# A change to a kernel

A Trainium2 kernel in Tile. Each change is traced through the code before it is run; then its result is given, and at the end why.

## The inputs

From the reference program:

~~~python
D_MODEL = 1024
BATCH = 1
SEQ = 512
DEPTH = 1
CHUNK = 64
Q_BLOCK = 128
N_HEADS_A = 4
HEAD_DIM_A = 128
D_QK_A = 2 * N_HEADS_A * HEAD_DIM_A
D_V_A = 2 * N_HEADS_A * HEAD_DIM_A
D_CONV = D_MODEL
CONV_WIDTH = 3
N_BUCKETS = 32
MAX_DISTANCE = 128
N_GROUPS = 4
EXPERTS_PER_GROUP = 8
N_EXPERTS = N_GROUPS * EXPERTS_PER_GROUP
TOP_K = 2
D_EXPERT = 512
MOE_BLOCK = 512
LN_EPS = 1e-5
RMS_EPS = 1e-6
DEEPNORM_ALPHA = (2.0 * DEPTH) ** 0.25
DEEPNORM_BETA = (8.0 * DEPTH) ** -0.25
N_IN = 2 * D_QK_A + D_V_A + 3 * D_CONV + 2 * D_MODEL
SPLITS = (D_QK_A, 2 * D_QK_A, 2 * D_QK_A + D_V_A,
          2 * D_QK_A + D_V_A + D_CONV, 2 * D_QK_A + D_V_A + 2 * D_CONV,
          2 * D_QK_A + D_V_A + 3 * D_CONV, 2 * D_QK_A + D_V_A + 3 * D_CONV + D_MODEL)
kernel_name = 'hybrid_diffattn_shortconv_hiermoe_deepnorm'
~~~

The reference program's inputs, by name, type and shape:

~~~text
x: float32 [1, 512, 1024]
ln_in_g: float32 [1024]
ln_in_b: float32 [1024]
w_in: float32 [1, 1024, 8192]
b_gate: float32 [1, 2, 1024]
lambda_q: float32 [1, 2, 128]
lambda_k: float32 [1, 2, 128]
subln_g: float32 [1, 256]
rel_bias: float32 [32, 4]
conv_w: float32 [1, 3, 1, 1024]
w_a_proj: float32 [1, 1024, 1024]
w_b_proj: float32 [1, 1024, 1024]
w_o: float32 [1, 1024, 1024]
ln1_g: float32 [1, 1024]
ln1_b: float32 [1, 1024]
w_group: float32 [1, 1024, 4]
b_group: float32 [1, 4]
w_sub: float32 [1, 4, 1024, 8]
b_sub: float32 [1, 4, 8]
w_gate_e: float32 [1, 32, 1024, 512]
w_up_e: float32 [1, 32, 1024, 512]
w_down_e: float32 [1, 32, 512, 1024]
ln2_g: float32 [1, 1024]
ln2_b: float32 [1, 1024]
~~~

## The kernel

This version passes the check below. Parts that the changes do not touch are left out, as marked.

~~~python
from contextlib import ExitStack
import numpy as np
import concourse.bass as bass
import concourse.tile as tile
from concourse import mybir
from concourse._compat import with_exitstack
from concourse.masks import make_identity
F32 = mybir.dt.float32
F32R = mybir.dt.float32r
BF = mybir.dt.bfloat16
I32 = mybir.dt.int32
AF = mybir.ActivationFunctionType
OP = mybir.AluOpType
AX = mybir.AxisListType
PE, ACT, DVE = mybir.EngineType.PE, mybir.EngineType.Activation, mybir.EngineType.DVE
PSUM = bass.MemoryType.PSUM
DRAM = bass.MemoryType.DRAM
S, D = 512, 1024
NT = S // 128
KC = D // 128
H = 4
NE, DE = 32, 512
ALPHA = 2.0 ** 0.25
LAM_INIT = 0.8 - 0.6
SCALE = 128.0 ** -0.5
NEG = -1e30
# ... lines 27 to 32 stand in the diff
    ctx.enter_context(tc.manual_schedule())
    pages = ctx.enter_context(tc.tile_pool(name="pages", bufs=NPAGE))
    small = ctx.enter_context(tc.tile_pool(name="small", bufs=1))
    dram = ctx.enter_context(tc.tile_pool(name="dram", bufs=1, space=DRAM))
    mix = ExitStack()
    work = mix.enter_context(tc.tile_pool(name="work", bufs=2))
    def page(name, shape=(128, 2048), dt=F32):
        return pages.tile(list(shape), dt, name=name, tag="pg")
    class Late:
        def __init__(self, name, dt):
            self.name, self.dt, self.pages = name, dt, {}
        def at(self, k):
# ... lines 45 to 48 left out
    def rows_of(w):
        return w.rearrange("(k p) c -> p k c", p=128)
# ... lines 51 to 55 left out
        nc.vector.tensor_scalar(v, src, scale, eps, op0=OP.mult, op1=OP.add)
# ... lines 57 to 72 left out
        while gens and (until is None or until in gens):
            gens = [g for g in gens if next(g, "end") != "end"]
        return gens
    HALF = (slice(0, 512), slice(512, 1024))
    def norm_stats(t):
        st = work.tile([128, 4, 6], F32, name="ln_st")
# ... lines 79 to 92 left out
        steps = norm_steps(st)
        mv, rs = next(steps)
        for _ in range(lead):
# ... lines 96 to 103 left out
    early = mix.enter_context(tc.tile_pool(name="early", bufs=1))
    relb = early.tile([32, H], F32, name="relb")
    setup = page("setup")
    onehot = setup[0:32, 0:640]
# ... lines 108 to 116 left out
    ident = small.tile([128, 128], F32, name="ident")
    make_identity(nc, ident)
    ones = small.tile([128, 128], F32, name="ones")
    nc.gpsimd.memset(ones, 1.0)
    class Unit:
        def __init__(self, src, name):
            self.src, self.name = src, name
        def load(self):
            self.raw = page("raw_" + self.name, (128, KC, 256))
            nc.sync.dma_start(self.raw, self.src)
# ... lines 127 to 139 left out
    wa, wb, wo = rows_of(a["w_a_proj"][0]), rows_of(a["w_b_proj"][0]), rows_of(a["w_o"][0])
# ... lines 141 to 148 left out
    for j in range(4):
        units.append(Unit(wo[:, :, 256 * j:256 * j + 256], f"wo{j}"))
    NU = len(units)
    state = {"load": 0, "split": 0}
    def prep(load_to, split_to, *engs):
        while state["load"] < min(load_to, NU):
            units[state["load"]].load()
            state["load"] += 1
        while state["split"] < min(split_to, NU):
            units[state["split"]].split(*engs)
# ... lines 159 to 185 stand in the diff
    ps_mm = mix.enter_context(tc.tile_pool(name="ps_mm", bufs=3, space=PSUM))
    ps_lg = mix.enter_context(tc.tile_pool(name="ps_lg", bufs=2, space=PSUM))
    ps_tp = mix.enter_context(tc.tile_pool(name="ps_tp", bufs=2, space=PSUM))
    ps_pv = mix.enter_context(tc.tile_pool(name="ps_pv", bufs=1, space=PSUM))
    for j in range(3):
        units[j].load()
        nc.sync.dma_start(u(j + 1), x_rows[j + 1])
    state["load"] = 3
    UTH = [page(f"uth{i}", (128, 4, S), F32R) for i in range(2)]
# ... lines 195 to 199 left out
            ps = ps_tp.tile([128, 512], F32, name="tp")
# ... lines 201 to 208 left out
    def tok_group(unit, lh, ll, tt, dst):
        ps = ps_mm.tile([128, 512], F32, name="mm")
        o = ps[:, 0:256]
        sl = slice(tt * 128, (tt + 1) * 128)
# ... lines 213 to 231 left out
        steps = norm_steps(norm_stats(u(tt)))
# ... lines 233 to 240 left out
            ps = ps_lg.tile([128, 512], F32, name="lg")
# ... lines 242 to 309 left out
    ps = ps_tp.tile([128, 512], F32, name="tp")
# ... lines 311 to 314 left out
    ps = ps_tp.tile([128, 512], F32, name="tp")
    nc.tensor.matmul(ps[:, 0:1], ones[0:1, :], lam2[:, 3:4])
    nc.vector.tensor_copy(nlam, ps[:, 0:1])
    ps = ps_tp.tile([128, 512], F32, name="tp")
# ... lines 319 to 329 left out
        lg = [ps_lg.tile([128, 512], F32, name="lg") for _ in range(2)]
        sm = work.tile([128, 8], F32, name="sm", bufs=6)
# ... lines 332 to 349 left out
        ps = ps_tp.tile([128, 512], F32, name="tp")
        for kt in range(qb + 1):
            nc.tensor.transpose(ps[:, kt * 128:(kt + 1) * 128], P[:, 0, kt * 128:(kt + 1) * 128], ident)
        pt = att.tile([128, 512], F32, name="pt")
# ... lines 354 to 366 left out
        ps = ps_tp.tile([128, 512], F32, name="tp")
        sl = slice(qb * 128, (qb + 1) * 128)
# ... lines 369 to 396 left out
        ps = ps_mm.tile([128, 512], F32, name="mm")
        sl = slice(c * 128, (c + 1) * 128)
# ... lines 399 to 405 left out
    for tt in range(NT):
# ... lines 407 to 411 left out
    for tt in range(NT):
# ... lines 413 to 418 left out
        for kind in range(2):
# ... lines 420 to 443 left out
    while behind.run or behind.todo:
        behind.step()
    if dump:
        for i in range(2):
            dump("oth", OTH.pages[i].rearrange("p t c -> p (t c)").bitcast(F32), i)
    for j in range(4):
        for c in range(2):
            k = 2 * j + c
            col_group(units[ui], c, oth, otl, lambda o: nc.vector.tensor_mul(m(k), o, m(k)))
# ... lines 453 to 460 stand in the diff
                   allow_small_or_imprecise_dtypes=True)
    tri = early.tile([128, 128], BF, name="tri")
    onesb = early.tile([128, 128], BF, name="onesb")
# ... lines 464 to 492 stand in the diff
        def after_cc(c, o):
            nc.scalar.copy(T[:, c], o)
        def after_ch(c, o):
            k = 2 * j + c
            z, y = T[:, c], T[:, 2 + c]
            tap = lambda i: pcol[:, 16 + 8 * i + k:17 + 8 * i + k]
            nc.vector.tensor_mul(z, o, z)
            nc.scalar.activation(y, z, AF.Identity, scale=tap(2))
            nc.vector.scalar_tensor_tensor(y[:, 1:], z[:, :S - 1], tap(1), y[:, 1:],
# ... lines 502 to 547 left out
    def o_group(j, tt):
        dst = u(tt)[:, j * 256:(j + 1) * 256]
# ... lines 550 to 555 left out
    rows, gates = {}, {}
    def turn_x(tt):
        if tt % 2 == 0:
            XH.append(page(f"xh{tt}", (128, 2, D), F32R))
            XL.append(page(f"xl{tt}", (128, 2, D), F32R))
        x2 = u(tt)
        xt = att.tile([128, KC, 128], F32, name="xt", tag="p", bufs=3)
        for i in range(2):
            ps = ps_tp.tile([128, 512], F32, name="tp")
            for k in range(4):
                nc.tensor.transpose(ps[:, k * 128:(k + 1) * 128],
                                    x2[:, (i * 4 + k) * 128:(i * 4 + k + 1) * 128], ident)
            nc.scalar.copy(xt[:, 4 * i:4 * i + 4], ps.rearrange("p (k t) -> p k t", k=4))
# ... lines 569 to 576 stand in the diff
        ps = ps_pv.tile([128, 256], F32, name="pv")
        for k in range(KC):
            nc.tensor.matmul(ps[:, 0:36], xt[:, k, :], wr[:, k, :], start=(k == 0), stop=(k == KC - 1))
        rows[tt] = ps[:, 0:36]
    grouped = lambda ap: ap.rearrange("p (g s) -> p g s", g=4)
    def gate_steps(tt):
        L = work.tile([128, 36], F32, name="L", bufs=1)
        nc.vector.tensor_add(L, rows.pop(tt), rbias)
        yield
        w = work.tile([128, 16], F32, name="rw")
        col = lambda i: w[:, i:i + 1]
        t4 = work.tile([128, 4], F32, name="t4", bufs=1)
        no = work.tile([128, 4], F32, name="no", bufs=1)
        ms = work.tile([128, NE], F32, name="ms", bufs=1)
        ky = work.tile([128, NE], F32, name="ky", bufs=1)
        oh = [work.tile([128, NE], F32, name=f"oh{i}") for i in range(2)]
# ... lines 593 to 599 left out
        nc.vector.reduce_max(col(3), no, axis=AX.X)
# ... lines 601 to 605 left out
        for i in range(2):
# ... lines 607 to 614 left out
            if i == 0:
                nc.vector.scalar_tensor_tensor(ms, oh[0], 3 * NEG, ms, op0=OP.mult, op1=OP.add)
                yield
        nc.vector.tensor_add(MEM[:, tt, :], oh[0], oh[1])
        nc.vector.tensor_sub(col(8), col(5), col(4))
    def rank(tt):
        mem = MEM[:, tt, :]
        rk = ps_tp.tile([128, 512], F32, name="tp")
        for i in range(tt):
            nc.tensor.matmul(rk[:, 0:NE], onesb, MEM[:, i, :], start=(i == 0), stop=False)
# ... lines 625 to 634 stand in the diff
    def weight_steps(tt):
        w, oh = gates.pop(tt)
        col = lambda i: w[:, i:i + 1]
        g = experts.view(G[:, tt, :])
        nc.vector.scalar_tensor_tensor(col(10), col(9), 1.0, col(2), op0=OP.add, op1=OP.mult)
        yield
        nc.vector.reciprocal(col(11), col(10))
        yield
        nc.vector.tensor_mul(col(12), col(11), col(9))
        nc.vector.tensor_scalar(g, grouped(oh[0]), col(11), None, op0=OP.mult)
# ... lines 645 to 685 stand in the diff
        for j in range(4):
            if tt == 0 and j < 2:
                prep(NU, NU - 1 + j, nc.gpsimd)
# ... lines 689 to 780 stand in the diff
                nc.tensor.matmul(o, part(XH, tt)[:, sl], S_[:, tt], start=(tt == 0), stop=False)
# ... lines 782 to 1090 stand in the diff
    nb = work.tile([128, NT], F32, name="nb2", bufs=1)
    def sums(tt):
        banks[tt] = last_banks[2 * tt:2 * tt + 2]
        for h, ps in zip(HALF, banks[tt]):
            nc.tensor.matmul(ps, ident, u(tt)[:, h], start=True, stop=False)
# ... lines 1096 to 1105 stand in the diff
        yield
    def halves_on_vector(tt):
        return HALF if tt == NT - 1 else HALF[1:]
    def centre(tt):
        for h in halves_on_vector(tt):
            nc.vector.scalar_tensor_tensor(u(tt)[:, h], banks[tt][h.start // 512], mv[:, tt, 0:1], gb_2[:, 0, h],
                                           op0=OP.subtract, op1=OP.mult)
            yield
    def send(tt, h, eng=nc.sync):
# ... lines 1115 to 1140 left out
        for _ in range(4):
# ... lines 1142 to 1174 left out
~~~

## The check

Each version is built for the chip and then run in the instruction-level simulator with its race detector on. The run must end, and the outputs must be finite and agree with the reference within bounds. A version can fail by a data race, a semaphore race, a deadlock, NaN or inf, wrong values, a read of memory that it has not written, or a refusal by the build. The simulator fills memory that was never written with NaN and refuses most reads of bytes that still belong to an earlier tile. Tile gives a tile its slot at its first write; tiles of one tag take their slots in the order in which the code first writes them, while other ready work may be reordered; a deadlock over slots is found when the kernel is built. The race detector takes semaphore waits and drains, with what follows from them, as order. Queue order serves between TensorE's matmuls and transposes, except in the row-tile case below; on another engine it does not order a compute instruction's write after an earlier compute instruction's read, whatever the distance. It also counts as data races, when nothing orders them, two engines on one PSUM bank and 32-partition quadrant, reads included; two matmuls from different row tiles of one tiling mode into one bank and quadrant; and two Pool instructions in which different Q7 cores both read or both write the same 16 partitions, the cores being counted from each operand's start partition. A wait on an engine's compute instruction covers its earlier compute instructions. Most reads of SBUF or PSUM bytes last written under another tensor's name are refused, padding included.

## Change 1, to the kernel above

~~~diff
--- before.py
+++ after.py
@@ -27,6 +27,8 @@
 NPAGE = 22
 NDIFF = 640
 EARLY = 2
+NP = NE // 2
+AHEAD = 14
 @with_exitstack
 def block(ctx: ExitStack, tc, a, out, dump=None, stop=None):
     nc = tc.nc
@@ -159,27 +161,26 @@
             state["split"] += 1
     class Experts:
         def __init__(self):
-            self.free, self.next, self.tiles = 0, 0, {e: [] for e in range(NE)}
-            up = lambda n: a[n][0].rearrange("e (k p) f -> e p k f", p=128)
-            self.g, self.u, self.d = up("w_gate_e"), up("w_up_e"), up("w_down_e")
-            self.order = [(0, i) for i in range(4)]
-            for e in range(NE):
-                self.order += [(e + 1, i) for i in range(4) if e + 1 < NE] + [(e, 4), (e, 5)]
+            self.free, self.next, self.tiles = 0, 0, {}
+            two = "(h g s) (p k) f -> s h p g k f"
+            self.g, self.u = (a[n][0].rearrange(two, h=2, g=2, k=KC) for n in ("w_gate_e", "w_up_e"))
+            self.d = a["w_down_e"][0].rearrange("(h g s) (j p) c -> s h p j g c", h=2, g=2, p=128)
+            self.order = [(i, kind, n) for i in range(NP)
+                          for kind, n in [(c, n) for n in range(4) for c in "gu"] + [("d", n) for n in range(4)]]
         def load(self, more=0):
             self.free += more
-            while self.free and self.next < 6 * NE:
-                e, i = self.order[self.next]
-                if i < 4:
-                    t = page(f"we{e}_{i}", (128, 2, 2, DE))
-                    nc.sync.dma_start(t[:, :, 0], self.g[self.id(e), :, 2 * i:2 * i + 2])
-                    nc.sync.dma_start(t[:, :, 1], self.u[self.id(e), :, 2 * i:2 * i + 2])
+            while self.free and self.next < len(self.order):
+                i, kind, n = self.order[self.next]
+                src = getattr(self, kind)[i // 2, i % 2]
+                if kind == "d":
+                    t = page(f"w{kind}{i}_{n}", (128, 2, D))
+                    nc.sync.dma_start(t, src[:, n])
                 else:
-                    t = page(f"we{e}_{i}", (128, 2, D))
-                    nc.sync.dma_start(t, self.d[self.id(e), :, 2 * i - 8:2 * i - 6])
-                self.tiles[e].append(t)
+                    t = page(f"w{kind}{i}_{n}", (128, 2, 2, DE))
+                    nc.sync.dma_start(t, src[:, :, 2 * n:2 * n + 2])
+                self.tiles[i, kind, n] = t
                 self.next += 1
                 self.free -= 1
-        id = staticmethod(lambda e: e % 4 * 8 + e // 4)
         view = staticmethod(lambda ap: ap.rearrange("p (s g) -> p g s", g=4))
     experts = Experts()
     att = mix.enter_context(tc.tile_pool(name="att", bufs=2))
@@ -453,8 +454,8 @@
             if c == 0:
                 prep(ui + 3, ui + 2)
         ui += 1
-    iota1 = small.tile([128, 64], F32, name="iota1")
-    nc.gpsimd.iota(iota1, pattern=[[1, 64]], base=1, channel_multiplier=0,
+    iota1 = small.tile([128, 128], F32, name="iota1")
+    nc.gpsimd.iota(iota1, pattern=[[1, 128]], base=1, channel_multiplier=0,
                    allow_small_or_imprecise_dtypes=True)
     desc = small.tile([128, NE], F32, name="desc")
     nc.gpsimd.iota(desc, pattern=[[-1, NE]], base=NE, channel_multiplier=0,
@@ -464,29 +465,25 @@
     nc.gpsimd.memset(onesb, 1.0)
     nc.gpsimd.affine_select(out=tri, in_=onesb, pattern=[[1, 128]], compare_op=OP.is_gt, fill=0.0,
                             base=0, channel_multiplier=-1)
-    row = small.tile([128, 4], F32, name="row")
-    nc.gpsimd.iota(row[:, 0:1], pattern=[[0, 1]], base=0, channel_multiplier=1,
+    row1 = small.tile([128, 1], F32, name="row1")
+    nc.gpsimd.iota(row1, pattern=[[0, 1]], base=1, channel_multiplier=1,
                    allow_small_or_imprecise_dtypes=True)
-    slotc = small.tile([128, 4], F32, name="slotc")
-    slotd = small.tile([128, 4], F32, name="slotd")
-    for t, n in ((slotc, 4), (slotd, 2)):
-        for c in range(n):
-            r = t[:, c:c + 1]
-            nc.gpsimd.tensor_scalar(r, row[:, 0:1], 1.0 - 32 * c, None, op0=OP.add)
-            nc.gpsimd.tensor_scalar(row[:, 1:2], r, 1.0, 128.0, op0=OP.is_lt, op1=OP.mult)
-            nc.gpsimd.tensor_add(r, r, row[:, 1:2])
-            if n == 2:
-                nc.gpsimd.tensor_scalar(row[:, 1:2], r, 65.0, -64.0, op0=OP.is_ge, op1=OP.mult)
-                nc.gpsimd.tensor_add(r, r, row[:, 1:2])
-    nc.gpsimd.tensor_scalar(slotc, slotc, 64.0, None, op0=OP.add)
-    nc.gpsimd.tensor_copy(slotd[:, 2:4], slotd[:, 0:2])
+    pairs = small.tile([NP, NP], BF, name="pairs")
+    nc.gpsimd.tensor_copy(pairs, ident[0:NP, 0:NP])
+    expert_no = small.tile([128, NE], F32, name="expert_no")
+    nc.gpsimd.iota(expert_no, pattern=[[1, 8], [8, 4]], base=0, channel_multiplier=0,
+                   allow_small_or_imprecise_dtypes=True)
     XH, XL = [], []
     part = lambda t, tt: t[tt // 2][:, tt % 2, :]
     RK = small.tile([128, NT, NE], F32, name="rk")
     G = small.tile([128, NT, NE], F32, name="g")
+    GP = small.tile([128, NT, NP], F32, name="gp")
+    POS = small.tile([128, NT, NP], F32, name="pos")
+    POST = small.tile([NP, S], BF, name="post")
     MEM = early.tile([128, NT, NE], BF, name="mem")
-    RKT = small.tile([NE, S], BF, name="rkt")
-    CNT = small.tile([1, NE + 1], I32, name="cnt")
+    CNT = small.tile([128, NE], F32, name="cnt")
+    CAP = small.tile([128, NE], F32, name="cap")
+    SEL = small.tile([1, NP], I32, name="sel")
     czh, czl = Late("czh", F32R).at, Late("czl", F32R).at
     for j in range(4):
         T = page(f"conv{j}", (128, 4, S))
@@ -569,8 +566,10 @@
         rows[tt] = xt
     def parts_x(tt):
         x2 = u(tt)
-        nc.scalar.copy(part(XH, tt), x2)
-        nc.gpsimd.tensor_sub(part(XL, tt), x2, part(XH, tt).bitcast(F32))
+        xk = x2.rearrange("t (p k) -> t k p", k=KC)
+        h, l = (part(t, tt).rearrange("t (k p) -> t k p", k=KC) for t in (XH, XL))
+        nc.scalar.copy(h, xk)
+        nc.gpsimd.tensor_sub(l, xk, h.bitcast(F32))
         nc.gpsimd.tensor_scalar(x2, x2, ALPHA, None, op0=OP.mult)
     def logits(tt):
         xt = rows[tt]
@@ -625,10 +624,31 @@
         nc.tensor.matmul(rk[:, 0:NE], tri, mem, start=(tt == 0), stop=True)
         nc.vector.scalar_tensor_tensor(experts.view(RK[:, tt, :]), grouped(rk[:, 0:NE]), 1.0, grouped(mem),
                                        op0=OP.add, op1=OP.mult)
-    def rank_rows(tt):
-        ps = ps_tp.tile([128, 512], F32, name="tp")
-        nc.tensor.transpose(ps[0:NE, 0:128], RK[:, tt, :], ident)
-        nc.scalar.copy(RKT[:, tt * 128:(tt + 1) * 128], ps[0:NE, 0:128])
+    of_pair = lambda ap: ap.rearrange("p t (i j) -> p t i j", j=2)
+    def positions():
+        A, B = of_pair(RK)[:, :, :, 0], of_pair(RK)[:, :, :, 1]
+        ta, tb, tc_, td = (work.tile([128, NT, NP], F32, name=f"pos{i}", bufs=1) for i in range(4))
+        nc.gpsimd.tensor_scalar(ta, A, 32.5, -64.0, op0=OP.is_gt, op1=OP.mult)
+        nc.gpsimd.tensor_scalar(ta, ta, 32.0, None, op0=OP.add)
+        nc.gpsimd.tensor_add(ta, ta, A)
+        nc.vector.tensor_scalar(tb, A, 64.5, None, op0=OP.is_lt)
+        nc.vector.scalar_tensor_tensor(tb, A, 0.5, tb, op0=OP.is_gt, op1=OP.mult)
+        nc.vector.tensor_scalar(tc_, B, 64.5, -128.0, op0=OP.is_gt, op1=OP.mult)
+        nc.vector.scalar_tensor_tensor(tc_, tc_, 64.0, B, op0=OP.add, op1=OP.add)
+        nc.vector.scalar_tensor_tensor(tc_, B, 0.5, tc_, op0=OP.is_gt, op1=OP.mult)
+        nc.vector.tensor_tensor(td, B, CAP[:, 1::2].unsqueeze(1).to_broadcast([128, NT, NP]), op=OP.is_le)
+        nc.vector.tensor_mul(ta, ta, tb)
+        nc.vector.tensor_mul(tc_, tc_, td)
+        nc.vector.tensor_add(POS, ta, tc_)
+    def counts():
+        ct = ps_tp.tile([128, 512], F32, name="tp")
+        for i in range(NT):
+            nc.tensor.matmul(ct[:, 0:NE], onesb, MEM[:, i, :], start=(i == 0), stop=(i == NT - 1))
+        nc.vector.tensor_copy(experts.view(CNT), grouped(ct[:, 0:NE]))
+        nc.gpsimd.memset(CAP[:, 0::2], 64.0)
+        nc.vector.tensor_scalar(CAP[:, 1::2], CNT[:, 0::2], 32.5, 32.0, op0=OP.is_lt, op1=OP.mult)
+        nc.vector.tensor_scalar(CAP[:, 1::2], CAP[:, 1::2], 64.0, None, op0=OP.add)
+        nc.vector.tensor_scalar(SEL, CNT[0:1, 0::2], 32.5, None, op0=OP.is_lt)
     def ratio(tt):
         w, _ = gates[tt]
         nc.scalar.activation(w[:, 9:10], w[:, 8:9], AF.Exp)
@@ -645,41 +665,11 @@
         yield
         nc.vector.scalar_tensor_tensor(g, grouped(oh[1]), col(12), g, op0=OP.mult, op1=OP.add)
         yield
-    def slots(dst, g, tt):
-        nc.vector.tensor_tensor(dst, iota1.unsqueeze(1).to_broadcast([128, 4, 64]),
-                                RK[:, tt, 4 * g:4 * g + 4].unsqueeze(2).to_broadcast([128, 4, 64]),
+    def slots(dst, j, tt):
+        nc.vector.tensor_tensor(dst, iota1.unsqueeze(1).to_broadcast([128, 2, 128]),
+                                POS[:, tt, 2 * j:2 * j + 2].unsqueeze(2).to_broadcast([128, 2, 128]),
                                 op=OP.is_equal)
-    def weigh(sums, part, onehot, g, tt):
-        for e in range(0, 4, 2):
-            o = sums[:, e:e + 2]
-            nc.gpsimd.tensor_tensor(part if tt else o, onehot[:, e:e + 2].bitcast(F32),
-                                    G[:, tt, 4 * g + e:4 * g + e + 2].unsqueeze(2).to_broadcast([128, 2, 64]),
-                                    op=OP.mult)
-            if tt:
-                nc.gpsimd.tensor_add(o, o, part)
-    def slot_weights(dst, ps, sums):
-        nc.tensor.matmul(ps[:, 0:256], ones, sums)
-        nc.scalar.copy(dst, ps[:, 0:256].rearrange("p (e s) -> p e s", e=4))
     last = NT - 1
-    S0 = page("s0", (128, NT, 4, 64), F32R)
-    XG = page("xg0", (128, KC, 256))
-    SG = small.tile([128, 4, 64], F32, name="sg0")
-    sg_part = att.tile([128, 2, 64], F32, name="sg_part", tag="pt")
-    def dispatch_first():
-        banks = [(ps_lg if i < 2 else ps_mm).tile([128, 512], F32, name="lg" if i < 2 else "mm")
-                 for i in range(4)]
-        for t in banks:
-            nc.tensor.matmul(t, onesb, tri[:, 0:1].to_broadcast([128, 512]), start=True, stop=False)
-        return banks
-    def add_tile(banks, tt):
-        for k in range(KC):
-            o = banks[k // 2][:, (k % 2) * 256:(k % 2) * 256 + 256]
-            sl = slice(k * 128, (k + 1) * 128)
-            nc.tensor.matmul(o, part(XH, tt)[:, sl], S0[:, tt], start=False, stop=False)
-            nc.tensor.matmul(o, part(XL, tt)[:, sl], S0[:, tt], start=False, stop=(tt == last and k % 2 == 1))
-            if tt == last and k % 2:
-                i = k // 2
-                nc.scalar.copy(XG[:, 2 * i:2 * i + 2], banks[i].rearrange("p (k s) -> p k s", k=2))
     prep(NU, NU - 2, nc.gpsimd)
     experts.load(EARLY)
     for tt in range(NT):
@@ -689,92 +679,61 @@
             o_group(j, tt)
             if j == 0 and tt > 1:
                 ratio(tt - 2)
-                if tt > 2:
-                    rank_rows(tt - 3)
             if j == 2 and 0 < tt < last:
                 turn_x(tt - 1)
                 parts_x(tt - 1)
             if j == 2 and tt == last or j == 3 and tt == last - 1:
                 rank(tt - 2)
-                if tt == last:
-                    for i in range(2):
-                        slots(S0[:, i], 0, i)
             if j == 3 and 0 < tt < last:
                 logits(tt - 1)
         if tt == last:
             turn_x(last - 1)
             parts_x(last - 1)
-            banks = dispatch_first()
-            add_tile(banks, 0)
             logits(last - 1)
-            add_tile(banks, 1)
-            rank_rows(last - 2)
         layer_norm(u(tt), g1, b1, stats[tt], 4, *([gate_steps(tt - 1)] if 0 < tt < last else []),
                    *([weight_steps(tt - 2)] if tt > 1 else []))
         if dump:
             dump("x2", u(tt), tt)
     ui += 4
-    experts.load(11 - EARLY)
-    for i in range(2):
-        weigh(SG, sg_part, S0[:, i], 0, i)
+    experts.load(AHEAD - EARLY)
     turn_x(last)
     together(gate_steps(last - 1))
     logits(last)
     parts_x(last)
     ratio(last - 1)
     rank(last - 1)
-    slots(S0[:, last - 1], 0, last - 1)
-    rank_rows(last - 1)
-    add_tile(banks, last - 1)
     together(gate_steps(last), weight_steps(last - 1))
-    weigh(SG, sg_part, S0[:, last - 1], 0, last - 1)
     ratio(last)
+    counts()
     rank(last)
-    slots(S0[:, last], 0, last)
-    ct = ps_tp.tile([128, 512], F32, name="tp")
-    for i in range(NT):
-        nc.tensor.matmul(ct[0:1, 0:NE], onesb[:, 0:1], MEM[:, i, :], start=(i == 0), stop=(i == last))
-    nc.vector.tensor_copy(experts.view(CNT[:, 0:NE]), grouped(ct[0:1, 0:NE]))
-    nc.vector.reduce_max(CNT[:, NE:NE + 1], CNT[:, 0:NE], axis=AX.X)
-    rank_rows(last)
-    add_tile(banks, last)
+    positions()
     together(weight_steps(last))
-    weigh(SG, sg_part, S0[:, last], 0, last)
+    nc.gpsimd.tensor_add(GP, of_pair(G)[:, :, :, 0], of_pair(G)[:, :, :, 1])
     if dump:
         dump("rk", RK.rearrange("p t e -> p (t e)"), 0)
         dump("g", G.rearrange("p t e -> p (t e)"), 0)
+        dump("pos", POS.rearrange("p t e -> p (t e)"), 0)
         dump("cnt", CNT, 0)
     mix.close()
     work = ctx.enter_context(tc.tile_pool(name="late", bufs=2))
     mw = ctx.enter_context(tc.tile_pool(name="mw", bufs=2))
-    selb = mw.tile([NE, 16], F32, name="selb", bufs=1)
-    nc.gpsimd.iota(selb, pattern=[[0, 16]], base=0, channel_multiplier=1,
-                   allow_small_or_imprecise_dtypes=True)
-    for c in range(4):
-        for p in range(4):
-            if (p - c) % 4 >= 2:
-                o = selb[:, 4 * c + p:4 * c + p + 1]
-                nc.gpsimd.tensor_scalar(o, o, -1.0, None, op0=OP.add)
     ps_y = ctx.enter_context(tc.tile_pool(name="ps_y", bufs=1, space=PSUM))
     ps_x = ctx.enter_context(tc.tile_pool(name="ps_x", bufs=4, space=PSUM))
     ps_gu = ctx.enter_context(tc.tile_pool(name="ps_gu", bufs=1, space=PSUM))
-    GU = [ps_gu.tile([128, 2, 2, 128], F32, name=f"gu{i}") for i in range(2)]
-    Y = [ps_y.tile([128, 2, 256], F32, name=f"y{i}") for i in range(2)]
-    for t in (*(t[:, 1] for t in GU), *Y):
-        nc.vector.memset(t, 0.0)
-    def dispatch(g):
-        S_ = mw.tile([128, NT, 4, 64], F32R, name="S", bufs=1)
+    GU = [ps_gu.tile([128, DE], F32, name=f"gu{i}") for i in range(2)]
+    Y = [ps_y.tile([128, 512], F32, name=f"y{i}") for i in range(2)]
+    bank = lambda: ps_x.tile([128, 512], F32, name="x")
+    disp, weight = {}, {}
+    def dispatch(j):
+        S_ = mw.tile([128, NT, 2, 128], F32R, name="S", bufs=1)
         for tt in range(NT):
-            slots(S_[:, tt], g, tt)
-        yield
-        XG = page(f"xg{g}", (128, KC, 256))
-        WR = mw.tile([128, 4, 64], F32, name="WR")
-        disp[g] = XG, WR
-        for tt in range(NT):
-            weigh(WR, sg_part, S_[:, tt], g, tt)
+            slots(S_[:, tt], j, tt)
+        XG = page(f"xg{j}", (128, KC, 256))
+        disp[j] = XG
+        yield
         for k in range(KC):
             if k % 2 == 0:
-                ps = ps_x.tile([128, 512], F32, name="x")
+                ps = bank()
             o = ps[:, (k % 2) * 256:(k % 2) * 256 + 256]
             sl = slice(k * 128, (k + 1) * 128)
             for tt in range(NT):
@@ -782,309 +741,217 @@
                 nc.tensor.matmul(o, part(XL, tt)[:, sl], S_[:, tt], start=False, stop=(tt == NT - 1))
             if k % 2:
                 nc.scalar.copy(XG[:, k - 1:k + 1], ps.rearrange("p (k s) -> p k s", k=2))
-            yield
-        slot_weights(WR, ps_x.tile([128, 512], F32, name="x"), WR)
-    def up_round(gu, x, pg):
+                yield
+        ps = bank()
+        for i in range(2):
+            for tt in range(NT):
+                nc.tensor.matmul(ps[:, 2 * i:2 * i + 2], S_[:, tt, i].bitcast(F32), GP[:, tt, 2 * j:2 * j + 2],
+                                 start=(tt == 0), stop=(tt == NT - 1))
+        w = mw.tile([128, 4], F32, name="w")
+        nc.scalar.copy(w, ps[:, 0:4])
+        for i in range(2):
+            weight[2 * j + i] = w[:, 3 * i:3 * i + 1]
+        yield
+    def select(i):
+        return nc.values_load(SEL[0:1, i:i + 1], engines=(PE,), min_val=0, max_val=1,
+                              skip_runtime_bounds_check_because="a comparison's result")
+    def of_rows(t, sel, p):
+        t = t[:, bass.ds(sel, 1)] if p == 0 else t[:, p // 2:p // 2 + 1]
+        return t.rearrange("p o c -> p (o c)")
+    def up(i, sel):
+        base = i % 2 * 128
         for k in range(KC):
-            for j in range(4):
-                nc.tensor.matmul(gu[32 * j:32 * j + 32], x(k),
-                                 pg[k // 2][:, k % 2, :, j * 128:(j + 1) * 128],
-                                 start=(k == 0), stop=(k == KC - 1))
-    def down_round(y, r, ht, pg):
+            for t, kind in zip(GU, "gu"):
+                w = experts.tiles[i, kind, k // 2][:, :, k % 2]
+                for p in range(4):
+                    nc.tensor.matmul(t[32 * p:32 * p + 32], disp[i // 2][:, k, base + 32 * p:base + 32 * p + 32],
+                                     of_rows(w, sel, p), start=(k == 0), stop=(k == KC - 1))
+            if k % 2:
+                experts.load(2)
+            yield
+    def act(gate, up_, w):
+        h = mw.tile([128, DE], F32, name="h", bufs=1)
+        nc.scalar.activation(h, gate, AF.Silu)
+        nc.vector.scalar_tensor_tensor(h, h, w, up_, op0=OP.mult, op1=OP.mult)
+        return h
+    def turn(h):
+        ps = bank()
         for f in range(4):
-            for p in range(4):
-                c = (p - r) % 4
-                nc.tensor.matmul(y(c)[32 * p:32 * p + 32], ht[:, f],
-                                 pg[4 + f // 2][:, f % 2, c * 256:(c + 1) * 256],
-                                 start=(f == 0), stop=(f == 3))
-    def count(e, engines=(PE, ACT, DVE)):
-        return nc.values_load(CNT[0:1, e:e + 1], engines=engines, min_val=0, max_val=S,
-                              skip_runtime_bounds_check_because="a count of at most S tokens")
-    def act(dst, gu):
-        sil = mw.tile([128, 2, 128], F32, name="sil", bufs=1)
-        nc.scalar.activation(sil, gu[:, :, 0, :], AF.Silu)
-        nc.vector.tensor_mul(dst, sil, gu[:, :, 1, :])
-    def gate_up(e, n):
-        XG, _ = disp[e // 4]
-        gu = GU[e % 2]
-        pg = experts.tiles[e]
-        x = lambda q: lambda k: XG[:, k, (e % 4) * 64 + q * 32:(e % 4) * 64 + q * 32 + 32]
-        up_round(gu[:, 0], x(0), pg)
-        with tc.If(n > 32):
-            with tc.If(n > 64) as many:
-                so, rows = more_rows(e)
-                up_round(gu[:, 1], x(1), pg)
-                gate_up_more(e, n, so, rows)
-            with many.Else():
-                up_round(gu[:, 1], x(1), pg)
-        h = mw.tile([128, 2, 128], F32, name="h")
-        act(h, gu)
-        return h
-    def weighted(ht, ps, w, q):
-        nc.vector.tensor_mul(ht, ps.rearrange("p q (j s) -> p q j s", j=4),
-                             w.rearrange("p (q s) -> p q s", q=q).unsqueeze(2)
-                             .to_broadcast([128, q, 4, 32]))
-    def turn(e, h):
-        _, WR = disp[e // 4]
-        ps = ps_x.tile([128, 4, 128], F32, name="x")
-        for q in range(2):
-            nc.tensor.transpose(ps[:, q], h[:, q], ident)
-        ht = mw.tile([128, 2, 4, 32], F32, name="ht", bufs=1)
-        weighted(ht, ps[:, 0:2], WR[:, e % 4], 2)
+            nc.tensor.transpose(ps[:, f * 128:(f + 1) * 128], h[:, f * 128:(f + 1) * 128], ident)
+        ht = mw.tile([128, 4, 128], F32, name="ht")
+        nc.scalar.copy(ht, ps.rearrange("p (f s) -> p f s", f=4))
         return ht
-    def halves(YS, *ys):
-        for i, y in enumerate(ys):
-            nc.scalar.copy(YS[:, 0, 2 * i:2 * i + 2], y)
-        for i, y in enumerate(ys):
-            c = slice(2 * i, 2 * i + 2)
+    def down(i, sel, ht):
+        for f in range(4):
+            for hf in range(2):
+                w = experts.tiles[i, "d", f][:, :, HALF[hf]]
+                for p in range(4):
+                    nc.tensor.matmul(Y[hf][32 * p:32 * p + 32], ht[:, f, 32 * p:32 * p + 32],
+                                     of_rows(w, sel, p), start=(f == 0), stop=(f == 3))
+        experts.load(4)
+    def parts_y(ys):
+        YS = mw.tile([128, 2, D], F32R, name="ys", bufs=1)
+        for c, y in zip(HALF, ys):
+            nc.scalar.copy(YS[:, 0, c], y)
+        for c, y in zip(HALF, ys):
             nc.vector.tensor_sub(YS[:, 1, c], y, YS[:, 0, c].bitcast(F32))
-    def rows_of_tile(sel, slots, tt, st=None, **kw):
-        ps = ps_x.tile([128, 512], F32, name="x")
-        for c in range(4):
-            nc.tensor.matmul(ps[:, c * 128:(c + 1) * 128], sel[:, c],
-                             RKT[:, tt * 128:(tt + 1) * 128])
-        if st is None:
-            st = mw.tile([128, 4, 128], F32R, name="st", **kw)
-        nc.vector.tensor_tensor(st, ps.rearrange("p (c t) -> p c t", c=4),
-                                slots.unsqueeze(2).to_broadcast([128, 4, 128]), op=OP.is_equal)
+        return YS
+    def rows_of(i):
+        ps = bank()
+        nc.tensor.matmul(ps, pairs[:, i:i + 1].to_broadcast([NP, 128]), POST)
+        st = mw.tile([128, S], F32R, name="st", bufs=1)
+        nc.vector.tensor_scalar(st, ps, row1, None, op0=OP.is_equal)
         return st
-    def add_rows(tt, hf, *parts):
-        ps = ps_x.tile([128, 512], F32, name="x")
-        for c in range(2):
-            o = ps[:, c * 256:(c + 1) * 256]
-            for j, (st, YS) in enumerate(parts):
-                for i in range(2):
-                    nc.tensor.matmul(o, st[:, 2 * hf + c], YS[:, i, 2 * hf + c],
-                                     start=(i + j == 0), stop=(i == 1 and j == len(parts) - 1))
-        o = u(tt)[:, HALF[hf]]
-        nc.vector.tensor_add(o, o, ps)
-    def combine(YS, row_tiles, st=None):
-        if st is None:
-            st = row_tiles(0)
-            yield
+    def combine(st, YS):
         for tt in range(NT):
-            now = st
-            if tt + 1 < NT:
-                st = row_tiles(tt + 1)
-            for hf in range(2):
-                add_rows(tt, hf, (now, YS))
+            for c in HALF:
+                ps = bank()
+                for n in range(2):
+                    nc.tensor.matmul(ps, st[:, tt * 128:(tt + 1) * 128], YS[:, n, c], start=(n == 0), stop=(n == 1))
+                o = u(tt)[:, c]
+                nc.vector.tensor_add(o, o, ps)
                 yield
-    def select(experts_of_row, e, **kw):
-        sel = mw.tile([NE, 4, 128], BF, name="sel", bufs=1, **kw)
-        nc.vector.tensor_scalar(sel.rearrange("p c (q s) -> p (c q) s", s=32), experts_of_row,
-                                float(e), None, op0=OP.is_equal)
-        return sel
-    def select_pair(e, **kw):
-        return select(selb.unsqueeze(2).to_broadcast([NE, 16, 32]), e, **kw)
     def advance(gen, n=99):
         for _ in range(n):
             if gen is None or next(gen, "end") == "end":
                 return
-    more = {}
-    def more_rows(e):
-        so = mw.tile([128, NT, 128], F32R, name="so", bufs=1)
-        for i in range(2):
-            nc.vector.scalar_tensor_tensor(so[:, :, 64 * i:64 * i + 64],
-                                           iota1.unsqueeze(1).to_broadcast([128, NT, 64]), 64.0 * (i + 1),
-                                           RK[:, :, e:e + 1].to_broadcast([128, NT, 64]),
-                                           op0=OP.add, op1=OP.is_equal)
-        rows = page("more")
-        for hf in range(2):
-            ps = ps_x.tile([128, 512], F32, name="x")
-            for tt in range(NT):
-                nc.tensor.matmul(ps, so[:, tt], part(XH, tt)[:, HALF[hf]], start=(tt == 0), stop=False)
-                nc.tensor.matmul(ps, so[:, tt], part(XL, tt)[:, HALF[hf]], start=False, stop=(tt == NT - 1))
-            nc.scalar.copy(rows[:, HALF[hf]], ps)
-        return so, rows
-    def gate_up_more(e, n, so, rows):
-        pg = experts.tiles[e]
-        xt = rows[:, 1024:2048].rearrange("p (k s) -> p k s", k=KC)
-        for i in range(2):
-            ps = ps_x.tile([128, 512], F32, name="x")
+    NCH = small.tile([128, NE], F32, name="nch")
+    START = small.tile([128, NE], F32, name="start")
+    NPASS = small.tile([1, 1], I32, name="npass")
+    OVER = small.tile([128, NT, NE], F32, name="over")
+    PASS = small.tile([128, 1], F32, name="pass")
+    def count_over():
+        t, o = (mw.tile([128, NE], F32, name=f"over{i}", bufs=1) for i in range(2))
+        nc.gpsimd.tensor_sub(o, CNT, CAP)
+        nc.gpsimd.tensor_scalar(NCH, o, 0.5, None, op0=OP.is_gt)
+        for n in (128.5, 256.5, 384.5):
+            nc.gpsimd.tensor_scalar(t, o, n, None, op0=OP.is_gt)
+            nc.gpsimd.tensor_add(NCH, NCH, t)
+        nc.gpsimd.tensor_copy(o, NCH)
+        for n in (1, 2, 4, 8, 16):
+            nc.gpsimd.tensor_copy(t, o)
+            nc.gpsimd.tensor_add(o[:, n:], t[:, n:], t[:, :NE - n])
+        nc.gpsimd.tensor_sub(START, o, NCH)
+        nc.gpsimd.tensor_copy(NPASS, o[0:1, NE - 1:NE])
+        nc.gpsimd.tensor_sub(OVER, RK, CAP.unsqueeze(1).to_broadcast([128, NT, NE]))
+        nc.gpsimd.memset(PASS, 0.0)
+    def one_pass():
+        sm = mw.tile([128, 6, NE], F32, name="sm", bufs=1)
+        t4 = mw.tile([128, 3, NT], F32, name="t4", bufs=1)
+        no = mw.tile([1, 1], I32, name="no", bufs=1)
+        big = mw.tile([128, NT, NE], F32, name="big", bufs=1)
+        chunk, ind, tmp = sm[:, 0], sm[:, 1], sm[:, 2]
+        col = lambda i: sm[:, 3, i:i + 1]
+        nc.vector.tensor_scalar(chunk, START, PASS, -1.0, op0=OP.subtract, op1=OP.mult)
+        nc.vector.tensor_tensor(tmp, chunk, NCH, op=OP.is_lt)
+        nc.vector.scalar_tensor_tensor(ind, chunk, -0.5, tmp, op0=OP.is_gt, op1=OP.mult)
+        nc.vector.tensor_scalar(PASS, PASS, 1.0, None, op0=OP.add)
+        nc.vector.tensor_mul(tmp, ind, expert_no)
+        nc.vector.reduce_sum(col(0), tmp, axis=AX.X)
+        nc.vector.tensor_copy(no, col(0)[0:1])
+        ev = nc.values_load(no[0:1, 0:1], min_val=0, max_val=NE - 1)
+        pages_ = {}
+        for n in range(2):
+            for c, w in (("g", "w_gate_e"), ("u", "w_up_e")):
+                t = page(f"over{c}{n}", (128, 4, DE))
+                nc.sync.dma_start(t, a[w][0].rearrange("e (p k) f -> e p k f", k=KC)[bass.ds(ev, 1), :, 4 * n:4 * n + 4])
+                pages_[c, n] = t
+        for n in range(2):
+            t = page(f"overd{n}", (128, 2, D))
+            nc.sync.dma_start(t, a["w_down_e"][0].rearrange("e (j p) c -> e p j c", p=128)[bass.ds(ev, 1), :, 2 * n:2 * n + 2])
+            pages_["d", n] = t
+        nc.vector.tensor_mul(tmp, ind, chunk)
+        nc.vector.reduce_sum(col(1), tmp, axis=AX.X)
+        nc.vector.tensor_scalar(col(1), col(1), 128.0, None, op0=OP.mult)
+        each = ind.unsqueeze(1).to_broadcast([128, NT, NE])
+        nc.vector.tensor_tensor(big, OVER, each, op=OP.mult)
+        nc.vector.reduce_sum(t4[:, 0], big, axis=AX.X)
+        nc.vector.tensor_scalar(t4[:, 0], t4[:, 0], col(1), None, op0=OP.subtract)
+        nc.vector.tensor_tensor(big, experts_g, each, op=OP.mult)
+        nc.vector.reduce_sum(t4[:, 1], big, axis=AX.X)
+        so = mw.tile([128, NT, 128], F32R, name="so", tag="S", bufs=1)
+        for tt in range(NT):
+            nc.vector.tensor_scalar(so[:, tt], iota1, t4[:, 0, tt:tt + 1], None, op0=OP.is_equal)
+        xt = page("over_x", (128, KC, 128))
+        for n in range(2):
+            ps = bank()
             for k in range(4):
-                nc.tensor.transpose(ps[:, k * 128:(k + 1) * 128],
-                                    rows[:, (4 * i + k) * 128:(4 * i + k + 1) * 128], ident)
-            nc.scalar.copy(xt[:, 4 * i:4 * i + 4], ps.rearrange("p (k s) -> p k s", k=4))
-        gu = [ps_x.tile([128, 2, 2, 128], F32, name="x") for _ in range(2)]
-        for t in gu:
-            nc.vector.memset(t, 0.0)
-        ps = ps_x.tile([128, 512], F32, name="x")
+                o = ps[:, k * 128:(k + 1) * 128]
+                sl = slice((4 * n + k) * 128, (4 * n + k + 1) * 128)
+                for tt in range(NT):
+                    nc.tensor.matmul(o, part(XH, tt)[:, sl], so[:, tt], start=(tt == 0), stop=False)
+                    nc.tensor.matmul(o, part(XL, tt)[:, sl], so[:, tt], start=False, stop=(tt == NT - 1))
+            nc.scalar.copy(xt[:, 4 * n:4 * n + 4], ps.rearrange("p (k s) -> p k s", k=4))
+        ps = bank()
         for tt in range(NT):
-            nc.tensor.matmul(ps[:, 0:128], G[:, tt, e:e + 1].to_broadcast([128, 128]), so[:, tt].bitcast(F32),
+            nc.tensor.matmul(ps[:, 0:2], so[:, tt].bitcast(F32), t4[:, 1, tt:tt + 1].to_broadcast([128, 2]),
                              start=(tt == 0), stop=(tt == NT - 1))
-        wo_ = mw.tile([128, 128], F32, name="wo")
-        nc.vector.tensor_copy(wo_, ps[:, 0:128])
-        x = lambda r: lambda k: xt[:, k, 32 * r:32 * r + 32]
-        up_round(gu[0][:, 0], x(0), pg)
-        for r in range(1, 4):
-            with tc.If(n > 64 + 32 * r):
-                up_round(gu[r // 2][:, r % 2], x(r), pg)
-        h = mw.tile([128, 4, 128], F32, name="hm")
-        for i in range(2):
-            act(h[:, 2 * i:2 * i + 2], gu[i])
-        more[e] = h, wo_
-    def turn_more(e):
-        h, wo_ = more.pop(e)
-        ps = ps_x.tile([128, 4, 128], F32, name="x")
-        for r in range(4):
-            nc.tensor.transpose(ps[:, r], h[:, r], ident)
-        ht = mw.tile([128, 4, 4, 32], F32, name="htm", bufs=1)
-        weighted(ht, ps, wo_, 4)
-        return ht
-    def down_more(e, n, ht):
-        pg = experts.tiles[e]
-        ys = []
-        for i in range(2):
-            ps = ps_x.tile([128, 512], F32, name="x")
-            nc.vector.memset(ps, 0.0)
-            ys.append(ps.rearrange("p (c d) -> p c d", c=2))
-        sel = select(row[0:NE, 0:1].unsqueeze(2).to_broadcast([NE, 16, 32]), e, tag="sil")
-        row_tiles = lambda tt: rows_of_tile(sel, slotc, tt, tag=("sp", "so")[tt % 2], bufs=1)
-        st = row_tiles(0)
-        y = lambda c: ys[c // 2][:, c % 2]
-        down_round(y, 0, ht[:, 0], pg)
-        for r in range(1, 4):
-            with tc.If(n > 64 + 32 * r):
-                down_round(y, r, ht[:, r], pg)
-        YS = page("ys_more", (128, 2, 4, 256), F32R)
-        halves(YS, *ys)
-        advance(combine(YS, row_tiles, st))
-    def down(e, n, ht):
-        pg = experts.tiles[e]
-        y = lambda c: Y[c // 2][:, c % 2]
-        r = 2 * (e % 2)
-        down_round(y, r, ht[:, 0], pg)
-        with tc.If(n > 32):
-            with tc.If(n > 64) as many:
-                t = turn_more(e)
-                down_round(y, r + 1, ht[:, 1], pg)
-                down_more(e, n, t)
-            with many.Else():
-                down_round(y, r + 1, ht[:, 1], pg)
-    WR = mw.tile([128, 4, 64], F32, name="WR")
-    sg_part = mw.tile([128, 2, 64], F32, name="sg_part", bufs=1)
-    disp = {0: (XG, WR)}
-    def the_rest(n):
-        with tc.If(n > 192):
-            nth = mw.tile([128, 1], F32, name="nth", bufs=1)
-            lrow = page("lrow", (128, 16, 128))
-            late, le = (lrow[:, i].rearrange("p (t e) -> p t e", e=NE) for i in range(2))
-            oh = lrow[:, 2, 0:NE]
-            nc.vector.memset(nth, float(NE + 1))
-            for tt in range(NT):
-                nc.vector.scalar_tensor_tensor(late[:, tt].rearrange("p (g s) -> p g s", g=4),
-                                               experts.view(RK[:, tt, :]), 192.5, experts.view(G[:, tt, :]),
-                                               op0=OP.is_gt, op1=OP.mult)
-            identr = mw.tile([128, 128], F32R, name="identr", tag="sil", bufs=1)
-            F = page("more")
-            nc.vector.tensor_copy(identr, ident)
-            with tc.For_i(0, NE, 1) as ev:
-                pg = []
-                for i in range(4):
-                    t = page(f"lw{i}", (128, 2, 2, DE))
-                    nc.sync.dma_start(t[:, :, 0], experts.g[bass.ds(ev, 1), :, 2 * i:2 * i + 2])
-                    nc.sync.dma_start(t[:, :, 1], experts.u[bass.ds(ev, 1), :, 2 * i:2 * i + 2])
-                    pg.append(t)
-                for i in range(2):
-                    t = page(f"lw{4 + i}", (128, 2, D))
-                    nc.sync.dma_start(t, experts.d[bass.ds(ev, 1), :, 2 * i:2 * i + 2])
-                    pg.append(t)
-                gs = mw.tile([128, NT], F32, name="gs", bufs=1)
-                nc.vector.tensor_scalar(nth, nth, -1.0, None, op0=OP.add)
-                nc.vector.tensor_scalar(oh, desc, nth, None, op0=OP.is_equal)
-                nc.vector.tensor_tensor(le, late, oh.unsqueeze(1).to_broadcast([128, NT, NE]), op=OP.mult)
-                nc.vector.reduce_sum(gs, le, axis=AX.X)
-                for tt in range(NT):
-                    xt = F[:, 0:1024].rearrange("p (k s) -> p k s", k=KC)
-                    h = F[:, 1024:1536]
-                    ht = F[:, 1536:2048].rearrange("p (f s) -> p f s", f=4)
-                    for i in range(2):
-                        ps = ps_x.tile([128, 512], F32, name="x")
-                        for k in range(4):
-                            sl = slice((4 * i + k) * 128, (4 * i + k + 1) * 128)
-                            o = ps[:, k * 128:(k + 1) * 128]
-                            nc.tensor.matmul(o, part(XH, tt)[:, sl], identr, start=True, stop=False)
-                            nc.tensor.matmul(o, part(XL, tt)[:, sl], identr, start=False, stop=True)
-                        nc.scalar.copy(xt[:, 4 * i:4 * i + 4], ps.rearrange("p (k s) -> p k s", k=4))
-                    for j in range(2):
-                        ps = ps_x.tile([128, 512], F32, name="x")
-                        for k in range(KC):
-                            nc.tensor.matmul(ps, xt[:, k], pg[k // 2][:, k % 2, :, j * 256:(j + 1) * 256],
-                                             start=(k == 0), stop=(k == KC - 1))
-                        o = h[:, j * 256:(j + 1) * 256]
-                        nc.scalar.activation(o, ps[:, 0:256], AF.Silu)
-                        nc.vector.scalar_tensor_tensor(o, o, gs[:, tt:tt + 1], ps[:, 256:512],
-                                                       op0=OP.mult, op1=OP.mult)
-                    ps = ps_x.tile([128, 512], F32, name="x")
-                    for f in range(4):
-                        nc.tensor.transpose(ps[:, f * 128:(f + 1) * 128], h[:, f * 128:(f + 1) * 128], ident)
-                    nc.scalar.copy(ht, ps.rearrange("p (f s) -> p f s", f=4))
-                    for hf in range(2):
-                        ps = ps_x.tile([128, 512], F32, name="x")
-                        for f in range(4):
-                            nc.tensor.matmul(ps, ht[:, f], pg[4 + f // 2][:, f % 2, hf * 512:(hf + 1) * 512],
-                                             start=(f == 0), stop=(f == 3))
-                        o = u(tt)[:, hf * 512:(hf + 1) * 512]
-                        nc.vector.tensor_add(o, o, ps)
-    n, h = {}, {}
-    adding = coming = None
-    def rows_ahead(sel):
-        rows = page("rows", (128, NT, 4, 128), F32R)
+        w = mw.tile([128, 4], F32, name="w")
+        nc.scalar.copy(w[:, 0:2], ps[:, 0:2])
+        ps = bank()
         for tt in range(NT):
-            rows_of_tile(sel, slotd, tt, rows[:, tt])
-        return rows
-    n[0] = count(0)
-    for e in range(NE + 1):
-        if e < NE:
-            if e % 4 == 0 and e + 4 < NE:
-                coming = dispatch(e // 4 + 1)
-                advance(coming, 1)
-            if e + 1 < NE:
-                n[e + 1] = count(e + 1)
-            h[e] = gate_up(e, n[e])
-            experts.load(4)
-            if e == 0:
-                slot_weights(WR, ps_x.tile([128, 512], F32, name="x"), SG)
-                experts.load(1)
-                advance(coming, 2)
-                down(0, n[0], turn(0, h[0]))
-                experts.load(2)
-                continue
-        if e == NE - 1:
+            nc.tensor.transpose(ps[:, tt * 128:(tt + 1) * 128], so[:, tt].bitcast(F32), ident)
+        st = mw.tile([128, S], F32R, name="st2", bufs=1)
+        nc.scalar.copy(st, ps)
+        gu = [bank() for _ in range(2)]
+        for k in range(KC):
+            for t, c in zip(gu, "gu"):
+                nc.tensor.matmul(t, xt[:, k], pages_[c, k // 4][:, k % 4], start=(k == 0), stop=(k == KC - 1))
+        ht = turn(act(*gu, w[:, 0:1]))
+        ys = [bank() for _ in range(2)]
+        for f in range(4):
+            for t, c in zip(ys, HALF):
+                nc.tensor.matmul(t, ht[:, f], pages_["d", f // 2][:, f % 2, c], start=(f == 0), stop=(f == 3))
+        advance(combine(st, parts_y(ys)))
+    experts_g = G
+    POS_T = bank()
+    for tt in range(NT):
+        nc.tensor.transpose(POS_T[0:NP, tt * 128:(tt + 1) * 128], POS[:, tt], ident)
+    nc.scalar.copy(POST, POS_T[0:NP])
+    coming = dispatch(0)
+    advance(coming, 2)
+    sels = {0: select(0)}
+    steps = up(0, sels[0])
+    for _ in range(3):
+        advance(coming, 1)
+        advance(steps, 2)
+    advance(coming)
+    adding = None
+    for i in range(NP):
+        if i % 2 == 0 and i + 2 < NP:
+            coming = dispatch(i // 2 + 1)
+            advance(coming, 1)
+        if i + 1 < NP:
+            sels[i + 1] = select(i + 1)
+        advance(steps)
+        h = act(*GU, weight[i])
+        if i == 0:
+            count_over()
+        else:
+            st = rows_of(i - 1)
+            adding = combine(st, YS)
+        if i == NP - 1:
             gb_2 = page("gb_2", (128, 2, D))
             nc.sync.dma_start(gb_2[:, 0], a["ln2_g"].to_broadcast([128, D]))
             nc.sync.dma_start(gb_2[:, 1], a["ln2_b"].to_broadcast([128, D]))
-        if e > 1:
-            advance(adding, 1)
-            ht = turn(e - 1, h[e - 1])
-            if e < NE:
-                advance(coming, 2)
-            advance(adding, 1)
-        elif e < NE:
-            advance(coming, 2)
-        if e == NE - 2:
-            sel = select_pair(e, tag="S")
-        if e == NE:
-            advance(adding)
-            the_rest(most)
-        if e > 1:
-            advance(adding, 1)
-            down(e - 1, n[e - 1], ht)
-            experts.load(2)
-            advance(adding, 2)
-            if e == NE - 2:
-                last_rows = rows_ahead(sel)
-                most = nc.values_load(CNT[0:1, NE:NE + 1], min_val=0, max_val=S)
-        if e % 4 == 3:
+        for _ in range(2):
+            advance(coming, 1)
+            advance(adding, 3)
+        ht = turn(h)
+        advance(adding, 2)
+        if i % 2:
             advance(coming)
-        if e and e % 2 == 0:
-            YS = page(f"ys{e}", (128, 2, 4, 256), F32R)
-            halves(YS, *Y)
-            if e < NE:
-                adding = combine(YS, lambda tt, sel=select_pair(e - 2): rows_of_tile(sel, slotd, tt))
-    last_banks = [t.rearrange("p a b c -> p (a b c)") for t in GU]
-    last_banks += [ps_x.tile([128, 512], F32, name="x") for _ in range(4)]
-    last_banks += [t.rearrange("p c d -> p (c d)") for t in Y]
+        if i == NP - 1:
+            npass = nc.values_load(NPASS[0:1, 0:1], min_val=0, max_val=16)
+            with tc.If(npass > 0):
+                with tc.For_i(0, npass):
+                    one_pass()
+        down(i, sels[i], ht)
+        YS = parts_y(Y)
+        if i + 1 < NP:
+            steps = up(i + 1, sels[i + 1])
+    last_rows = rows_of(NP - 1)
+    last_banks = [*GU, *(bank() for _ in range(4)), *Y]
     banks = {}
     mv = work.tile([128, NT, 2], F32, name="mv2", bufs=1)
     rs = work.tile([128, NT], F32, name="rs2", bufs=1)
@@ -1096,10 +963,9 @@
         st = work.tile([128, 2, 6], F32, name="st2", bufs=3)
         yield
         for hf, ps in enumerate(banks[tt]):
-            for c in range(2):
-                for i in range(2):
-                    nc.tensor.matmul(ps[:, c * 256:(c + 1) * 256], last_rows[:, tt, 2 * hf + c],
-                                     YS[:, i, 2 * hf + c], start=False, stop=(c + i == 2))
+            for i in range(2):
+                nc.tensor.matmul(ps, last_rows[:, tt * 128:(tt + 1) * 128], YS[:, i, HALF[hf]],
+                                 start=False, stop=(i == 1))
             nc.vector.bn_stats(st[:, hf], ps)
             yield
         nc.vector.bn_aggr(mv[:, tt], st)
~~~

### Trace

1. Hunks in order.
   - `NP=16` and `AHEAD=14` are added.
   - `Experts` loads pair tiles: 4 gate, 4 up and 4 down pages per pair, tag "pg".
   - `iota1` grows to 128. `row/slotc/slotd/RKT/SG` go. `row1, pairs, expert_no, GP, POS, POST, CAP, SEL` come, and `CNT` becomes [128,32] F32.
   - `parts_x` writes XH/XL permuted.
   - `rank_rows` gives way to `positions` and `counts`.
   - `slots` reads POS. `weigh`, S0 and the early dispatch go.
   - The tail is rebuilt: GU and Y are four whole banks; there are new `dispatch, up, act, turn, down, parts_y, rows_of, combine`; a `one_pass` loop handles overflow.
   - The final sums use `last_rows` with 512-wide matmuls.

2. Expert numbering. `"(h g s) (p k) f -> s h p g k f"` gives id (2h+g)*8+s. The view `"p (s g) -> p g s"` puts group g, member s at column 4s+g. Pair 5 has s=2, h=1: columns 10 and 11, groups 2 and 3, ids 18 and 26. The load uses `[i // 2, i % 2]` = [2,1], the same ids. `expert_no` with `[[1, 8], [8, 4]]` gives s+8g, in agreement.

3. Contraction order. Weight rows are d=8p+k. `xk = x2.rearrange("t (p k) -> t k p")` is written into `"t (k p)"`, so XH column 128k+p holds x[8p+k]. Dispatch takes columns `k*128` onward as lhsT, so XG[p,k] is x[8p+k]. Down rows use (j p), matching the transposes of `h[:, f*128...]`.

4. Positions. Rank 1 of A: -64*0+32+1=33. Rank 32 gives 64, rank 33 gives 1, rank 64 gives 32; 65 is cut by `64.5`. B rank 1 gives 65, 64 gives 128, 65 gives 1, 96 gives 32. B beyond 64 survives only with CAP 96, set when A's count is below 32.5, so strip 0 is then free. SEL is 1 exactly then, and `of_rows` picks B for p=0; p=1 gives index 0, p=2,3 give 1. Nonmembers give 0 and iota1 starts at 1. The layout is consistent.

5. Can one token be in both members of a pair, so that POS and GP add two of them? Pair members lie in different groups. The gate uses a four-wide `no`, masks, and one denominator `col(2)` for both choices, which fits one group per token; the selecting lines 593 to 614 are partly left out. The printed lines show no contradiction.

6. Writers before readers. `counts()` follows `gate_steps(last)`, so MEM is complete; `CNT` is filled on all 128 partitions through `onesb`. CAP gets its even columns from Pool and odd ones from Vector, then is read by `positions()`, which follows `rank(last)`. GP follows `weight_steps(last)`. POST is filled from four transposes before `rows_of`. Its values are at most 128, exact in bf16. SEL is an integer 0 or 1.

7. Pages. Resident are XH 2, XL 2 and, as the old counts suggest, u 2. Weights hold 14 credits; XG holds at most two: 22 of 22. Pair 0: `up` yields 4 times `load(2)`, each after the last read of g_n and u_n; `down` adds 4. That is 12 in, 12 out. XG(j+1) is first written at i=2j, after up(2j-1), the last reader of XG(j-1). At i=15 the live ones are 6, four down pages and gb_2; `one_pass` adds 7, making 18. No slot cycle appears.

8. Generators. Dispatch yields once after slots, four times after odd k, once after weights. Prelude: `advance(coming, 2)` finishes k=0,1; then each trip prepares two further k before `up` reads the earlier two; k=6,7 are ready when i=0 finishes `up`. At i=0 three yields of dispatch(1) are consumed; at i=1 two more and then `if i % 2: advance(coming)`, before up(2). `combine` has eight yields; 3+3+2 exhausts it, so `st` and `ys`, with one buffer each, are free before being rewritten. At i=0 `adding` is None and YS is unused.

9. Weights. Block i of the bank holds S_i^T times two GP columns, so the matching entry is 2i+i; `w[:, 3 * i:3 * i + 1]` is right. The second group's start clears bits only after the first group is complete. The w tile has two buffers, and the next w is written after act of the odd pair.

10. PSUM. ps_y 2, ps_x 4 and ps_gu 2 make eight. The GU memset is gone: is any part of GU unwritten? Four 32-row strips of 512 columns cover the bank. The strips are column tiles with K=128, so there is no row-tile conflict. In `act` ScalarE reads GU[0] and VectorE reads GU[1]; in `parts_y` Tile orders both readers of each bank, since it serializes same-bank pairs. Each Vector instruction has one PSUM tensor. The K=16 matmul of `rows_of` has a bank to itself.

11. Dynamic operand. `t[:, bass.ds(sel, 1)]` on the PE moving operand has size 1, followed by `"p o c -> p (o c)"`. Joining a unit dimension loses nothing; a refusal would be builder behaviour that is not shown. The offset steps inside the partition, so dim 0 keeps its partitions, as the Trainium skill's SBUF page requires.

12. Overflow. NCH counts 128-row chunks; the prefix over 1,2,4,8,16 is inclusive, and START subtracts. chunk = PASS-START; ind marks one expert; `t4[:, 0]` is OVER minus 128*chunk. With 1024 assignments the total stays below 16. `h` has one buffer and is already transposed; `ht` has two, leaving the outer one for down(15). `ys` of pair 14 is consumed. `no` is copied to I32 before the load. `tc.For_i(0, npass)` omits the step; a default is plausible but not shown.

13. Space. Pages take 180224 bytes. The mw tiles: S 4096, w 64, h 2048, ht 4096, ys 8192, st 2048, st2 2048, over 256, sm 768, big 512, t4 and no 96: 24224. The old set came to about 24704. Printed small tiles rise from about 4736 to 5568. The net growth is about 350 bytes in the tail; left-out tiles prevent a closed total. In the mixing phase `pos0..3` add 1 KiB and small adds under 1 KiB.

14. End. `last_banks` is GU, four banks and Y, all plain [128,512]. `last_rows` takes one ps_x slot, read and released before those. YS is from pair 15; pairs 0 to 14 are already in u. Accumulation follows a start matmul with `ident`.

15. Weighing. No fault was found in numbering, order, slots or banks. Remaining doubts are the builder's view of the unit-dimension merge, the default step of the loop, and space. The riskiest new access is the register-indexed weight read in `of_rows`, closed by `min_val=0, max_val=1` on a SEL that `counts()` wrote. A pass is forecast.

Verdict before the run: it passes the check (chance of passing: 73 in 100).

### Result

The version passed the check. It also gave the right result on a Trainium2 chip.

## Why change 1 passed

A near version deadlocked:

~~~text
DeadlockException: Deadlock detected!
Tile ht_8283 (needed by I-8111, BassTileConditionalBlock from kernel.py::946) is waiting for a slot of tag 'ht' (without tag= or offset=, a tile's tag is its name) of pool 'mw' (bufs=1); all of that tag's slots are held by ht_8087.
If the tiles on a line above must be live at the same time, raise bufs= for their tag or give some of them another tag.
  line 1037, in kernel: with tile.TileContext(nc) as tc:
~~~

From that version to this one:

~~~diff
--- before.py
+++ after.py
@@ -779,5 +779,5 @@
         for f in range(4):
             nc.tensor.transpose(ps[:, f * 128:(f + 1) * 128], h[:, f * 128:(f + 1) * 128], ident)
-        ht = mw.tile([128, 4, 128], F32, name="ht", bufs=1)
+        ht = mw.tile([128, 4, 128], F32, name="ht")
         nc.scalar.copy(ht, ps.rearrange("p (f s) -> p f s", f=4))
         return ht
~~~

The easiest place to break is the last pair. At i = NP - 1, `ht = turn(h)` writes a tile of tag `ht`. Then `with tc.If(npass > 0):` schedules its contents as one unit, and inside it `one_pass` calls `turn(act(*gu, w[:, 0:1]))`, which writes a second `ht`. The outer tile is read only afterwards, in `down(i, sels[i], ht)`. Both must therefore be live together, whether or not any pass runs at run time.

`ht = mw.tile([128, 4, 128], F32, name="ht")` takes its count from `tc.tile_pool(name="mw", bufs=2)`, so the inner tile gets the second slot.

The near version differs only by `bufs=1` on that tile. Its message says that `ht_8283`, needed by I-8111, a BassTileConditionalBlock, waits for a slot of tag `ht` held by `ht_8087`. Line 946, counted from the hunk header `+741,217`, is `with tc.If(npass > 0):`; tiles of one tag are first written in code order, so `ht_8087` is the outer tile of pair 15. The block cannot start without the slot, and the slot's last reader comes after the block. The slot rule comes from the message, the order from the code. The build stopped there, so that version gave no program.

The trace in hindsight. Step 12 decided it: "`ht` has two, leaving the outer one for down(15)" is the margin that the near version removed.

Step 13 is false. "The old set came to about 24704": the removed and kept `mw` tiles sum to 27264 bytes, with `hm` and `st` at 4096 each and `so`, `sp` and `htm` at 2048 each. The new 24224 is therefore 3040 less; with small tiles up 832, "net growth is about 350 bytes" is really a fall of 2208.

Step 5 leaned on left-out routing lines, and step 13 on left-out tiles. The result settles the unit-dimension merge in `of_rows`, the default step of `tc.For_i(0, npass)`, and space. Whether the test's inputs enter `one_pass` is not shown.

To carry over. When a helper that allocates a tile is called both before and inside a conditional block, check whether the outer tile is read after the block. If so, and the written order is kept, as here under `tc.manual_schedule()`, its tag needs at least a slot for each tile live at once, unless some of them get another tag, even if the branch may never be taken.
